# A change to a kernel

A Trainium2 kernel in raw Bass for eight cores. Each change is traced through the code before it is run; then its result is given, and at the end why.

## The reference

~~~python
import jax, jax.numpy as jnp
from jax import lax
import numpy as np
D_MODEL = 1024
BATCH = 4
SEQ = 4096
DEPTH = 4
CHUNK = 64
N_MEM = 256
N_BRANCH = 4
GROUPS = 4
GROUP_W = D_MODEL // 8
MIX_W = GROUPS * GROUP_W
SHORT_K = 3
POOL_WINDOWS = (2, 4, 8, 16)
SGU_BLOCK = 128
CONF_K = 31
D_FF = 2816
XA_HEADS = 4
XA_HEAD_DIM = D_MODEL // XA_HEADS
EPS = 1e-6
IN_COLS = 3 * MIX_W + MIX_W + 2 * MIX_W + 2 * MIX_W
IN_SPLITS = (MIX_W, 2 * MIX_W, 3 * MIX_W, 4 * MIX_W, 6 * MIX_W)
kernel_name = "hybrid_gated_conv_pool_sgu_conformer_block"
def rmsnorm(x, g):
    xf = x.astype(jnp.float32)
    y = xf * lax.rsqrt(jnp.mean(xf * xf, axis=-1, keepdims=True) + EPS)
    return (y * g.astype(jnp.float32)).astype(x.dtype)
def layernorm(x, g, b):
    xf = x.astype(jnp.float32)
    mu = jnp.mean(xf, axis=-1, keepdims=True)
    var = jnp.mean(jnp.square(xf - mu), axis=-1, keepdims=True)
    y = (xf - mu) * lax.rsqrt(var + EPS)
    return (y * g.astype(jnp.float32) + b.astype(jnp.float32)).astype(x.dtype)
def causal_depthwise_conv(x, w, b):
    k, c = w.shape
    y = lax.conv_general_dilated(x, w[:, None, :].astype(x.dtype), window_strides=(1,),
                                 padding=[(k - 1, 0)],
                                 dimension_numbers=('NWC', 'WIO', 'NWC'),
                                 feature_group_count=c)
    return y + b
def swiglu(h, w1, w3, w2):
    return (jax.nn.silu(h @ w1) * (h @ w3)) @ w2
def short_conv_mixer(xa, ba, ca, w, b):
    return ba * causal_depthwise_conv(ca * xa, w, b)
def pool_mixer(p, w_grp, scale):
    bsz, s, _ = p.shape
    pg = p.reshape(bsz, s, GROUPS, GROUP_W)
    pos = jnp.arange(1, s + 1, dtype=jnp.float32)
    outs = []
    for gi, win in enumerate(POOL_WINDOWS):
        xg = pg[:, :, gi].astype(jnp.float32)
        cs = jnp.cumsum(xg, axis=1)
        lag = jnp.pad(cs, ((0, 0), (win, 0), (0, 0)))[:, :s]
        mean = (cs - lag) / jnp.minimum(pos, float(win))[None, :, None]
        outs.append(mean - xg)
    pooled = jnp.stack(outs, axis=2).astype(p.dtype)
    mixed = jnp.einsum('bsgc,gcd->bsgd', pooled, w_grp)
    return mixed.reshape(bsz, s, MIX_W) * scale
def sgu_mixer(gc, ln_g, ln_b, ws, bs):
    bsz, s, _ = gc.shape
    gc = jax.nn.gelu(gc)
    u, v = jnp.split(gc, 2, axis=-1)
    v = layernorm(v, ln_g, ln_b)
    cidx = jnp.arange(SGU_BLOCK) // CHUNK
    mask = cidx[None, :] <= cidx[:, None]
    wm = jnp.where(mask[None], ws, jnp.zeros_like(ws))
    vb = v.reshape(bsz, s // SGU_BLOCK, SGU_BLOCK, GROUPS, GROUP_W)
    mixed = jnp.einsum('gij,bnjgc->bnigc', wm, vb) + bs.T[None, None, :, :, None]
    return u * mixed.reshape(bsz, s, MIX_W)
def conformer_conv_mixer(d, w, b, ln_g, ln_b):
    a, gate = jnp.split(d, 2, axis=-1)
    y = causal_depthwise_conv(a * jax.nn.sigmoid(gate), w, b)
    return jax.nn.silu(layernorm(y, ln_g, ln_b))
def memory_cross_attention(h, mem_n, wq, wk, wv, wo):
    bsz, s, _ = h.shape
    q = (h @ wq).reshape(bsz, s, XA_HEADS, XA_HEAD_DIM)
    k = (mem_n @ wk).reshape(bsz, -1, XA_HEADS, XA_HEAD_DIM)
    v = (mem_n @ wv).reshape(bsz, -1, XA_HEADS, XA_HEAD_DIM)
    scores = jnp.einsum('bshd,bmhd->bhsm', q.astype(jnp.float32), k.astype(jnp.float32))
    probs = jax.nn.softmax(scores * (XA_HEAD_DIM ** -0.5), axis=-1).astype(v.dtype)
    o = jnp.einsum('bhsm,bmhd->bshd', probs, v).reshape(bsz, s, D_MODEL)
    return o @ wo
def setup_inputs(seed: int = 0) -> dict:
    key = jax.random.key(seed)
    ks = iter(jax.random.split(key, 64))
    L, D = DEPTH, D_MODEL
    def w(shape, fan_in):
        return jax.random.normal(next(ks), shape, jnp.float32) * (fan_in ** -0.5)
    def gain(shape):
        return 1.0 + 0.05 * jax.random.normal(next(ks), shape, jnp.float32)
    def bias(shape, s=0.02):
        return s * jax.random.normal(next(ks), shape, jnp.float32)
    return {
        'x': jax.random.normal(next(ks), (BATCH, SEQ, D), jnp.float32),
        'mem': jax.random.normal(next(ks), (BATCH, N_MEM, D), jnp.float32),
        'ffn1_pre_g': gain((L, D)),
        'ffn1_post_g': gain((L, D)),
        'ffn1_w1': w((L, D, D_FF), D),
        'ffn1_w3': w((L, D, D_FF), D),
        'ffn1_w2': w((L, D_FF, D), D_FF),
        'mix_pre_g': gain((L, D)),
        'mix_post_g': gain((L, D)),
        'w_in': w((L, D, IN_COLS), D),
        'conv_a_w': w((L, SHORT_K, MIX_W), SHORT_K),
        'conv_a_b': bias((L, MIX_W)),
        'pool_w': w((L, GROUPS, GROUP_W, GROUP_W), GROUP_W),
        'pool_scale': gain((L, MIX_W)),
        'sgu_ln_g': gain((L, MIX_W)),
        'sgu_ln_b': bias((L, MIX_W)),
        'sgu_ws': w((L, GROUPS, SGU_BLOCK, SGU_BLOCK), SGU_BLOCK),
        'sgu_b': 1.0 + bias((L, GROUPS, SGU_BLOCK), 0.05),
        'conv_d_w': w((L, CONF_K, MIX_W), CONF_K),
        'conv_d_b': bias((L, MIX_W)),
        'conv_d_ln_g': gain((L, MIX_W)),
        'conv_d_ln_b': bias((L, MIX_W)),
        'w_branch': w((L, N_BRANCH, MIX_W, D), MIX_W),
        'w_gate': w((L, D, N_BRANCH * D), D),
        'b_gate': bias((L, N_BRANCH * D)),
        'w_o': w((L, D, D), D),
        'xa_pre_g': gain((L, D)),
        'xa_post_g': gain((L, D)),
        'mem_g': gain((L, D)),
        'xa_wq': w((L, D, D), D),
        'xa_wk': w((L, D, D), D),
        'xa_wv': w((L, D, D), D),
        'xa_wo': w((L, D, D), D),
        'ffn2_pre_g': gain((L, D)),
        'ffn2_post_g': gain((L, D)),
        'ffn2_w1': w((L, D, D_FF), D),
        'ffn2_w3': w((L, D, D_FF), D),
        'ffn2_w2': w((L, D_FF, D), D_FF),
    }
def reference(x, mem, ffn1_pre_g, ffn1_post_g, ffn1_w1, ffn1_w3, ffn1_w2,
              mix_pre_g, mix_post_g, w_in, conv_a_w, conv_a_b, pool_w, pool_scale,
              sgu_ln_g, sgu_ln_b, sgu_ws, sgu_b, conv_d_w, conv_d_b, conv_d_ln_g, conv_d_ln_b,
              w_branch, w_gate, b_gate, w_o,
              xa_pre_g, xa_post_g, mem_g, xa_wq, xa_wk, xa_wv, xa_wo,
              ffn2_pre_g, ffn2_post_g, ffn2_w1, ffn2_w3, ffn2_w2):
    bsz, s, _ = x.shape
    for l in range(DEPTH):
        h = rmsnorm(x, ffn1_pre_g[l])
        x = x + 0.5 * rmsnorm(swiglu(h, ffn1_w1[l], ffn1_w3[l], ffn1_w2[l]), ffn1_post_g[l])
        h = rmsnorm(x, mix_pre_g[l])
        z = h @ w_in[l]
        xa, ba, ca, p, gc, d = jnp.split(z, IN_SPLITS, axis=-1)
        y_a = short_conv_mixer(xa, ba, ca, conv_a_w[l], conv_a_b[l]) @ w_branch[l, 0]
        y_b = pool_mixer(p, pool_w[l], pool_scale[l]) @ w_branch[l, 1]
        y_c = sgu_mixer(gc, sgu_ln_g[l], sgu_ln_b[l], sgu_ws[l], sgu_b[l]) @ w_branch[l, 2]
        y_d = conformer_conv_mixer(d, conv_d_w[l], conv_d_b[l], conv_d_ln_g[l],
                                   conv_d_ln_b[l]) @ w_branch[l, 3]
        gates = jax.nn.sigmoid(h @ w_gate[l] + b_gate[l]).reshape(bsz, s, N_BRANCH, D_MODEL)
        merged = (gates[:, :, 0] * y_a + gates[:, :, 1] * y_b
                  + gates[:, :, 2] * y_c + gates[:, :, 3] * y_d)
        x = x + rmsnorm(merged @ w_o[l], mix_post_g[l])
        h = rmsnorm(x, xa_pre_g[l])
        mem_n = rmsnorm(mem, mem_g[l])
        xa_out = memory_cross_attention(h, mem_n, xa_wq[l], xa_wk[l], xa_wv[l], xa_wo[l])
        x = x + rmsnorm(xa_out, xa_post_g[l])
        h = rmsnorm(x, ffn2_pre_g[l])
        x = x + 0.5 * rmsnorm(swiglu(h, ffn2_w1[l], ffn2_w3[l], ffn2_w2[l]), ffn2_post_g[l])
    return x
~~~

## The kernel

This version passes the check below. Parts that the changes do not touch are left out, as marked.

~~~python
import contextlib
import numpy as np
import concourse.bass as bass
import concourse.mybir as mybir
from concourse.bass_utils import run_bass_kernel_spmd
F32 = mybir.dt.float32
BF16 = mybir.dt.bfloat16
I32 = mybir.dt.int32
AF = mybir.ActivationFunctionType
ALU = mybir.AluOpType
AX = mybir.AxisListType
NCORES = 8
# ... lines 13 to 16 left out
HALO = 256
TOK = OWN + HALO
GM = 768
NG = 3
# ... lines 21 to 26 stand in the diff
EPS = 1e-6
SLOT = 2048
NSLOT = 6
GRAN = 64
def rng(g, first):
    return max(g * GM, first), (g + 1) * GM
# ... lines 33 to 46 left out
def _items():
    it = []
    it += [(('f1_13', j), 2048) for j in range(NH)]
    it += [(('f1_2', c, h), 1408) for c in range(8) for h in range(2)]
    it += [('wsT', 512), ('poolw', 512)]
    it += [(('inD', j), 2048) for j in range(4)]
    it += [(('inCu', j), 2048) for j in range(2)]
    it += [(('inCv', j), 2048) for j in range(2)]
    it += [(('inB', j), 2048) for j in range(2)]
# ... lines 56 to 62 stand in the diff
    it += [(('f2_13', j), 2048) for j in range(NH)]
    it += [(('f2_2', c, h), 1408) for c in range(8) for h in range(2)]
    return it
ITEM_OFF = {}
# ... lines 67 to 71 left out
class Ctx:
# ... lines 73 to 115 left out
    def sbuf(self, name, shape, dt):
        self.space[name] = 's'
        return self.stack.enter_context(self.nc.sbuf_tensor(name, list(shape), dt))
# ... lines 119 to 225 left out
    def mm(self, groups):
        reads = []
        writes = []
        for out, pairs in groups:
            writes.append(out)
            for l, r in pairs:
                reads.append(l)
                reads.append(r)
        deps = self._deps(reads, writes)
        self._emit_waits('pe', deps)
        ins = None
        for out, pairs in groups:
            n = len(pairs)
            for i, (l, r) in enumerate(pairs):
                ins = self.nc.tensor.matmul(out, l, r, start=(i == 0), stop=(i == n - 1))
                self.nins += 1
        self.cnt['pe'] += 1
        us = sum(self.free(r) * 0.000417 + 0.0025 for _, pairs in groups for _, r in pairs)
        self.done['pe', self.cnt['pe']] = self._spend('pe', deps, us)
        ins.then_inc(self.sem['pe'], 1)
        self._record('pe', self.cnt['pe'], reads, writes)
# ... lines 247 to 276 left out
    def wait_all(self, e, sems):
        self._emit_waits(e, {s: self.cnt[s] for s in sems if self.cnt[s] > 0})
class Side:
    def __init__(self, k):
# ... lines 281 to 288 stand in the diff
        was, self.busy = self.busy, True
        try:
            t[1] = next(t[0])
        except StopIteration:
            self.tasks.remove(t)
        self.busy = was
    def _ready(self, t, slack):
        if t[1] is None:
            return True
        eng, aps = t[1]
        k = self.k
# ... lines 300 to 305 stand in the diff
            return
        for t in list(self.tasks):
            while t in self.tasks and not (t[2] is not None and t[2] in self.tasks) and self._ready(t, slack):
                self._piece(t)
    def finish(self, t):
        if t is None:
            return
        if t in self.tasks:
            self.finish(t[2])
        while t in self.tasks:
            self._piece(t)
class Buf:
    def __init__(self, t, words):
        self.t = t
        self.words = words
    def f32(self, off, n):
        assert off % 4 == 0 and off // 4 + n <= self.words, (off, n, self.words)
        return self.t[:, off // 4:off // 4 + n]
    def bf16(self, off, n):
        assert off % 4 == 0 and n % 2 == 0 and off // 4 + n // 2 <= self.words, (off, n, self.words)
        return self.t[:, off // 4:off // 4 + n // 2].bitcast(BF16)
def build_program(nlayers=DEPTH):
# ... lines 328 to 336 left out
    with contextlib.ExitStack() as st:
        k = Ctx(nc, st)
        side = Side(k)
# ... lines 340 to 347 left out
        biasT = k.sbuf("biasT", [128, 512], F32)
        wsT = k.sbuf("wsTs", [128, 512], BF16)
        poolw = k.sbuf("poolws", [128, 512], BF16)
        miscc = k.sbuf("misc_s", [128, 65 + 32], F32)
        identb = k.sbuf("identb", [128, 128], BF16)
        onesD = k.sbuf("onesD", [128, 128], BF16)
        ones512 = k.sbuf("ones512", [128, 128], BF16)
        ones1 = k.sbuf("ones1", [128, 128], BF16)
        frA = k.sbuf("frA", [128, 4, 2], F32)
        frB = k.sbuf("frB", [128, 4, 16], F32)
# ... lines 358 to 366 stand in the diff
        psi = {'n': 0, 'w': 0}
        held = []
        def PS(us=1.2):
            side.tick(0.5 * us)
            while len(held) > 4 and not side.busy:
                b = held[0]
                while b in held:
                    side._piece(holder[b])
            while psi['n'] % 8 in held:
                psi['n'] += 1
            i = psi['n'] % 8
            psi['n'] += 1
            return ps[i]
        bank = {p.name: i for i, p in enumerate(ps)}
        holder = {}
        def hold(*banks):
            held.extend(bank[p.name] for p in banks)
# ... lines 384 to 386 left out
        def release(p):
            held.remove(bank[p.name])
        def col(l, name, idx):
            o = COL[name] + idx
            return colt[l % 2][:, o:o + 1]
        def aps(*xs):
            return [x for x in xs if x is not None and not isinstance(x, (int, float))]
        def act(out, in_, func, bias=None, scale=None):
            kw = {}
            if bias is not None:
                kw['bias'] = bias
            if scale is not None:
                kw['scale'] = scale
            us = 0.19 + 0.00077 * k.free(in_) + (0.09 if aps(bias, scale) else 0.0)
            if func not in (AF.Copy, AF.Identity, AF.Square):
                tab = 'e' if func in (AF.Exp, AF.Ln) else func
                us += 1.28 if tab != k.table else 0.0
                k.table = tab
# ... lines 405 to 416 stand in the diff
        def stt(out, in0, scalar, in1, op0, op1):
            k.op('dve', lambda e: e.scalar_tensor_tensor(out=out, in0=in0, scalar=scalar, in1=in1, op0=op0, op1=op1),
                 aps(in0, scalar, in1), [out], dus(out))
        def vcopy(out, in_):
            k.op('dve', lambda e: e.tensor_copy(out=out, in_=in_), [in_], [out], dus(out))
        def vmemset(ap, val):
            k.op('dve', lambda e: e.memset(ap, val), (), [ap])
        def witem(l, name):
            off, ln = ITEM_OFF[name]
            s = psi['w'] % NSLOT
            psi['w'] += 1
            k.dma('pool', ssem[s], slots[s][:, 0:ln], ws_d[l, :, off:off + ln])
            return slots[s][:, 0:ln]
        def units(ap, nu, kc):
            return ap.rearrange("p (u k n) -> p u k n", u=nu, k=kc, n=128)
# ... lines 432 to 436 left out
        xb = [(g * GM + b0, bn) for g in range(NG) for b0, bn in split(GM)]
        for i, (t0, bn) in enumerate(xb):
            k.dma('sp', k.new_sem(f"xl{i}"), xT[:, :, t0:t0 + bn], x_d[:, :, t0:t0 + bn])
        vmemset(onesD[:, :], 1.0 / D)
        vmemset(ones512[:, :], 1.0 / 512)
        vmemset(ones1[:, :], 1.0)
        hmask = miscc[:, 0:1]
        pinv = miscc[:, 1:65].rearrange("p (g t) -> p g t", g=4)
        id32 = miscc[:, 65:97]
# ... lines 446 to 454 stand in the diff
            for c in range(8):
                yield 'a', [srcs[c]]
                act(q[:, c, 0:n], srcs[c], AF.Square)
            yield 'p', [q[:, c, 0:n] for c in range(8)]
            p = PS()
            k.mm([(p[:, 0:n], [(onesD[:, :], q[:, c, 0:n]) for c in range(8)])])
            act(rs[:, 0:n], p[:, 0:n], AF.Ln, bias=EPS, scale=1.0)
            act(rs[:, 0:n], rs[:, 0:n], AF.Exp, scale=-0.5)
        def pre_stats(lo, hi):
            for i, (b0, bn) in enumerate(split(hi - lo)):
# ... lines 465 to 478 left out
        outT = R1.f32(0, 8 * GM).rearrange("p (c t) -> p c t", c=8)
        def epi_block(l, x0, b0, bn, gname, coef, rs):
            yield from rstd_of([outT[:, c, b0:b0 + bn] for c in range(8)], bn, rs)
            for c in range(8):
                o = outT[:, c, b0:b0 + bn]
                xx = xT[:, c, x0:x0 + bn]
                yield 'd', [rs[:, 0:bn]]
                stt(o, o, col(l, gname, c), rs[:, 0:bn], ALU.mult, ALU.mult)
                stt(xx, o, coef, xx, ALU.mult, ALU.add)
        def epilogue(l, lo, hi, gname, coef):
            for i, (b0, bn) in enumerate(split(hi - lo)):
                yield from epi_block(l, lo + b0, b0, bn, gname, coef, rse[i])
# ... lines 491 to 493 left out
        def ffn_phase(l, pfx, pre, post, first, nxt):
            n = 0
            for g in range(NG):
                lo, hi = rng(g, first)
                BL = split(hi - lo)
                for j in range(NH):
                    wu = units(witem(l, (pfx + '_13', j)), 2, 8)
# ... lines 501 to 510 left out
                h_task = None
                if g < NG - 1:
                    h_task = norm_start(prenorm(l, *rng(g + 1, first), pre))
                elif nxt is not None:
                    h_task = norm_start(prenorm(nxt[0], *rng(0, nxt[1]), nxt[2]))
                for c in range(8):
                    w2 = [witem(l, (pfx + '_2', c, h)).rearrange("p (k n) -> p k n", n=128) for h in range(2)]
                    for b0, bn in BL:
                        p = PS(3.6)
                        k.mm([(p[:, 0:bn], [(w2[j // 11][:, j % 11, :], gT[:, j, b0:b0 + bn]) for j in range(NH)])])
# ... lines 521 to 547 stand in the diff
        def mixer_prelude(l):
            off, ln = ITEM_OFF['wsT']
            k.dma('pool', lsem['lwsT'], wsT[:, :], ws_d[l, :, off:off + ln])
# ... lines 551 to 555 left out
            yield 'd', [colt[l % 2][:, :]]
# ... lines 557 to 576 left out
        def mixer_group(l, g, nxt, prelude):
            lo, hi = rng(g, A_IN[l])
            os_, _ = rng(g, A_OUT[l])
# ... lines 580 to 582 left out
            OB = split(n)
            L = FR + n
            def zmm(unit, p0, pn):
                p = PS()
                k.mm([(p[:, 0:pn], [(unit[:, kc, :], hT[:, kc, p0 - lo:p0 - lo + pn]) for kc in range(8)])])
                return p
# ... lines 589 to 596 left out
            def replicate(j):
                r = rep[j]
                k.dma_batch('sp', rsem[j], [(r[32 * s:32 * s + 32, cg, 0:L - 1 - max(s, 3)],
                                             glu[j][32 * cg:32 * cg + 32, s + 1:L - max(s, 3) + s])
                                            for cg in range(4) for s in range(4)], [r[:, :, :]])
            nsg = 0
            for j in range(4):
                wu = units(witem(l, ('inD', j)), 2, 8)
                for b0, bn in zb:
                    p0 = z0 + b0
                    c0 = p0 - (os_ - FR)
                    p = zmm(wu[:, 1], p0, bn)
                    s = sig[nsg % 2]
                    nsg += 1
                    act(s[:, 0:bn], p[:, 0:bn], AF.Sigmoid)
# ... lines 612 to 618 stand in the diff
                for u in range(2):
                    for b0, bn in OB:
                        p = zmm(wu[:, u], os_ + b0, bn)
# ... lines 622 to 629 stand in the diff
                m = len(ts_)
                o = 32 * (i % 2)
                sm = lambda a, b: small[:, o + a:o + b]
                mv = sm(12, 12 + 2 * m)
# ... lines 634 to 645 stand in the diff
                         [sm(6 * q, 6 * q + 6)], [sm(12 + 2 * q, 14 + 2 * q)])
                yield 'd', [mv]
                ts(v, var, EPS, None, ALU.add)
                rsqrt_small(y, v, w)
# ... lines 650 to 658 stand in the diff
                          for c in range(4)])
                    hold(p2)
                    hold_for(chains[i], p2)
                    yield 'd', [p2[:, :]]
                    for c in range(4):
                        z = slice(c * 128, (c + 1) * 128)
                        stt(vt[:, z], p2[:, z], col(l, 'sgu_ln_g', c), biasT[:, z], ALU.mult, ALU.add)
                    release(p2)
                    a = max(os_, t * 128)
                    n_ = (t + 1) * 128 - a
                    f = 128 - n_
# ... lines 670 to 698 stand in the diff
                if q % 2 == 0:
                    wb = units(witem(l, ('inB', q // 2)), 2, 8)
                pb_ = pbuf[q % 2]
                for b0, bn in zb:
                    p0 = z0 + b0
# ... lines 704 to 713 stand in the diff
                sh = 1
                while sh < win:
                    f = FR - (win - 2 * sh)
                    tt(oth[:, f:L], cur[:, f:L], cur[:, f - sh:L - sh], ALU.add)
# ... lines 718 to 720 left out
                stt(po, cur[:, FR:L], 1.0 / win, pb_[:, FR:L], ALU.mult, ALU.subtract)
                if g == 0:
                    c = HALO - (os_ - FR)
                    t16 = small[:, 64:80]
                    tt(t16, cur[:, c:c + 16], pinv[:, q, :], ALU.mult)
                    tt(sB[:, q, c - FR:c - FR + 16], t16, pb_[:, c:c + 16], ALU.subtract)
                def fin(q=q):
                    for b0, bn in OB:
                        yield 'p', [sB[:, q, b0:b0 + bn]]
                        p = PS()
# ... lines 731 to 736 stand in the diff
                cx = cxs[j % 2]
                for b0, bn in zb:
                    p0 = z0 + b0
                    c0 = p0 - (os_ - FR)
                    p = zmm(wu[:, 0], p0, bn)
                    xs = xs_[nx % 2]
                    nx += 1
                    act(xs[:, 0:bn], p[:, 0:bn], AF.Copy)
                    p2 = zmm(wu[:, 1], p0, bn)
                    tt(cx[:, c0:c0 + bn], p2[:, 0:bn], xs[:, 0:bn], ALU.mult)
                fringe(cx, 2, frA[:, j, :])
                wu = units(witem(l, ('inAb', j)), 1, 8)
                for bi, (b0, bn) in enumerate(OB):
                    acc = accs[bi]
                    c0 = FR + b0
                    p = zmm(wu[:, 0], os_ + b0, bn)
                    act(acc[:, 0:bn], cx[:, c0:c0 + bn], AF.Identity,
                        scale=col(l, 'conv_a_w', 8 + j), bias=col(l, 'conv_a_b', j))
                    for tap in (1, 0):
                        s0 = c0 - 2 + tap
# ... lines 757 to 838 stand in the diff
        memt = RW.f32(0, 8 * NMEM).rearrange("p (c m) -> p c m", c=8)
        memn = R0.bf16(24576, 8 * NMEM).rearrange("p (c m) -> p c m", c=8)
        msq = R0.bf16(28672, 8 * NMEM).rearrange("p (c m) -> p c m", c=8)
        kT = RM.bf16(0, 8 * NMEM).rearrange("p (c m) -> p c m", c=8)
        vT = RM.bf16(4096, 8 * NMEM).rearrange("p (c m) -> p c m", c=8)
        Am = R0.bf16(0, 8192).rearrange("p (c m) -> p c m", c=8)
        Bm = R0.bf16(16384, 8192).rearrange("p (c d) -> p c d", c=8)
        pT = [RM.bf16(6144 * i, 8 * 384).rearrange("p (c t) -> p c t", c=8) for i in range(2)]
        ptile = [RW.bf16(2048 * i, 1024) for i in range(4)]
        def mem_norm(l):
            k.dma('sp', lsem['lmem'], RW.f32(0, 8 * NMEM), mem_d[:, :])
            yield 'd', [RW.f32(0, 8 * NMEM)]
            if l == 0:
                yield from rstd_of([memt[:, c, :] for c in range(8)], NMEM, mrs[:, :], msq)
            for c in range(8):
                yield 'd', [mrs[:, :]]
                stt(memn[:, c, :], memt[:, c, :], col(l, 'mem_g', c), mrs[:, :], ALU.mult, ALU.mult)
        def evict(i, out, in_):
            if i % 2:
                vcopy(out, in_)
# ... lines 859 to 864 stand in the diff
                    wu = units(witem(l, (nm, h)), 2, 8)
                    p = PS()
                    k.mm([(p[:, u * NMEM:(u + 1) * NMEM], [(wu[:, u, kc, :], memn[:, kc, :]) for kc in range(8)])
# ... lines 868 to 870 left out
            for h in range(4):
                wu = witem(l, ('wqT', h)).rearrange("p (e d) -> p e d", e=2)
                for dc in range(0, 8, 2):
                    p = PS()
# ... lines 875 to 879 left out
            for h in range(4):
                wu = witem(l, ('xo', h)).rearrange("p (e d) -> p e d", e=2)
# ... lines 882 to 888 left out
            def soft(i, p0, p1, tn, dst):
                o = 16 * i
                sm = lambda a, b: small[0:tn, o + a:o + b]
# ... lines 892 to 899 left out
                for h in range(4):
# ... lines 901 to 903 left out
                    act(pt[0:tn, h * 256:(h + 1) * 256], p[0:tn, (h % 2) * 256:(h % 2) * 256 + 256], AF.Exp,
                        bias=sm(4 + h, 5 + h), scale=1.0 / 16.0)
# ... lines 906 to 921 left out
                pp = PS()[:, :].bitcast(BF16).rearrange("p (c t) -> p c t", c=8)
# ... lines 923 to 927 left out
            def scores(n, b):
                g, b0, bn = b
                mine = []
                for t0 in range(0, bn, 128):
                    tn = min(128, bn - t0)
                    i = len(tiles) % 4
                    if len(tiles) >= 4:
                        side.finish(tiles[-4])
                    pp = []
                    for u in range(2):
                        p = PS()
                        k.mm([(p[0:tn, :], [(hT[:, kc, b0 + t0:b0 + t0 + tn], Am[:, kc, u * 512:(u + 1) * 512])
# ... lines 940 to 946 stand in the diff
                return mine
            def product(n, b, mine):
                g, b0, bn = b
                for t in mine:
                    side.finish(t)
                if n >= 2:
                    side.finish(eps[n - 2])
                o0 = (n % 2) * 384
                for c in range(8):
                    p = PS()
# ... lines 957 to 960 left out
            for g in range(NG):
                lo, hi = rng(g, A_OUT[l])
# ... lines 963 to 966 left out
            for n, b in enumerate(blocks):
                g = b[0]
                if n % 2 == 0:
                    side.finish(h_task)
                    h_task = None
# ... lines 972 to 978 left out
                if n % 2:
                    side.finish(st_task)
                    if g < NG - 1:
                        h_task = side.start(pre_apply(l, *rng(g + 1, A_OUT[l]), 'xa_pre'))
                    elif nxt is not None:
                        h_task = side.start(pre_apply(nxt[0], *rng(0, nxt[1]), nxt[2]))
                if before is not None:
                    product(*before)
# ... lines 987 to 992 stand in the diff
        PRE = {'ffn1': 'ffn1_pre', 'mix': 'mix_pre', 'xa': 'xa_pre', 'ffn2': 'ffn2_pre'}
        side.finish(norm_start(prenorm(0, *rng(0, A_IN[0]), 'ffn1_pre')))
        for i, (ph, l, first) in enumerate(phases):
# ... lines 996 to 999 left out
            if ph == 'ffn1':
                ffn_phase(l, 'f1', 'ffn1_pre', 'ffn1_post', first, nxt)
                prelude = side.start(mixer_prelude(l))
# ... lines 1003 to 1010 left out
        for t0, bn in xb:
# ... lines 1012 to 1019 left out
def _unit(W, s, kc):
    return W[:, s * 128:(s + 1) * 128].reshape(kc, 128, 128).transpose(1, 0, 2).reshape(128, kc * 128)
def _wide(W, kc):
    return W.reshape(kc, 128, W.shape[1]).transpose(1, 0, 2).reshape(128, kc * W.shape[1])
def _pack_layer(inp, l):
    f = lambda n: np.asarray(inp[n][l], dtype=np.float32)
    out = np.empty((128, WLEN), np.float32)
    def put(name, arr):
        off, ln = ITEM_OFF[name]
        assert arr.shape == (128, ln), (name, arr.shape, ln)
        out[:, off:off + ln] = arr
    cat = lambda *a: np.concatenate(a, 1)
# ... lines 1032 to 1041 left out
    for j in range(4):
        put(('inAxc', j), cat(cu(j * 128), cu(1024 + j * 128)))
        put(('inAb', j), cu(512 + j * 128))
        put(('inD', j), cat(cu(3072 + j * 128), cu(3584 + j * 128)))
    for j in range(2):
        put(('inB', j), cat(cu(1536 + 2 * j * 128), cu(1536 + (2 * j + 1) * 128)))
        put(('inCu', j), cat(cu(2048 + 2 * j * 128), cu(2048 + (2 * j + 1) * 128)))
        put(('inCv', j), _wide(win[j * 512:(j + 1) * 512, 2560:3072], 4))
    put('poolw', f('pool_w').transpose(1, 0, 2).reshape(128, 512))
    put('wsT', f('sgu_ws').transpose(2, 0, 1).reshape(128, 512))
# ... lines 1052 to 1059 stand in the diff
            put((nm, h), cat(_unit(W, 2 * h, 8), _unit(W, 2 * h + 1, 8)))
    wqT, xo = f('xa_wq').T, f('xa_wo')
    for h in range(4):
        put(('wqT', h), _wide(wqT[h * 256:(h + 1) * 256], 2))
        put(('xo', h), _wide(xo[h * 256:(h + 1) * 256], 2))
    return out
def _pack_cols(inp):
# ... lines 1067 to 1070 left out
    for l in range(DEPTH):
        b = l * NCOL
        def put(name, arr):
            cols[:, b + COL[name]:b + COL[name] + arr.shape[1]] = arr
# ... lines 1075 to 1128 left out
~~~

## The check

Each version is built for the chip and then run in the instruction-level simulator with its race detector on. The run must end, and the outputs must be finite and agree with the reference within bounds. A version can fail by a data race, a semaphore race, a deadlock, NaN or inf, wrong values, a read of memory that it has not written, or a refusal by the build. The simulator fills memory that was never written with NaN and refuses most reads of bytes that still belong to an earlier tile.

## Change 1, to the kernel above

~~~diff
--- before.py
+++ after.py
@@ -21,6 +21,9 @@
 A_IN = [0, 96, 128, 224]
 A_OUT = [96, 128, 224, 256]
 FR = 32
+PAIRS = ((2, 0), (1, 3))
+LAG = 4
+BEHIND = (8.0, 8.0, 4.0, 2.0)
 NMEM = 256
 DFF = 2816
 NH = DFF // 128
@@ -56,7 +59,8 @@
     for j in range(4):
         it += [(('inAxc', j), 2048), (('inAb', j), 1024)]
     for c in range(8):
-        it += [(('gate', c, h), 2048) for h in range(2)] + [(('branch', c), 2048)]
+        for h in range(2):
+            it += [(('gate', c, h), 2048), (('branch', c, h), 1024)]
     it += [(('wo', h), 2048) for h in range(4)]
     for n in ('wk', 'wv', 'wqT', 'xo'):
         it += [((n, h), 2048) for h in range(4)]
@@ -281,8 +285,8 @@
         self.k = k
         self.tasks = []
         self.busy = False
-    def start(self, gen, after=None):
-        t = [gen, None, after]
+    def start(self, gen, after=None, behind=0.0):
+        t = [gen, None, after, behind]
         self.tasks.append(t)
         return t
     def _piece(self, t):
@@ -300,6 +304,7 @@
         now = k.t['pe']
         if k.at(aps) > now + (0.0 if 'p' in eng else slack):
             return False
+        slack += t[3]
         return not (('a' in eng and k.t['act'] > now + slack) or ('d' in eng and k.t['dve'] > now + slack))
     def tick(self, slack=0.6):
         if self.busy:
@@ -358,9 +363,9 @@
         frD = k.sbuf("frD", [128, 4, FR], BF16)
         mrs = k.sbuf("mrs", [128, NMEM], F32)
         small = k.sbuf("small", [128, 96], F32)
-        R0 = Buf(k.sbuf("R0", [128, 34624 // 4], F32), 34624 // 4)
-        RM = Buf(k.sbuf("RM", [128, 12288 // 4], F32), 12288 // 4)
-        R1 = Buf(k.sbuf("R1", [128, 25024 // 4], F32), 25024 // 4)
+        R0 = Buf(k.sbuf("R0", [128, 34688 // 4], F32), 34688 // 4)
+        RM = Buf(k.sbuf("RM", [128, 12544 // 4], F32), 12544 // 4)
+        R1 = Buf(k.sbuf("R1", [128, 24576 // 4], F32), 24576 // 4)
         RN = Buf(k.sbuf("RN", [128, 12288 // 4], F32), 12288 // 4)
         RW = Buf(k.sbuf("RW", [128, 8192 // 4], F32), 8192 // 4)
         ps = [k.psum(f"ps{i}", [128, 512], F32) for i in range(8)]
@@ -405,12 +410,14 @@
             k.op('act', lambda e: e.activation(out=out, in_=in_, func=func, **kw), aps(in_, bias, scale), [out], us)
         def dus(ap):
             return 0.15 + 0.00106 * k.free(ap)
+        def bf(*aps):
+            return all(x.dtype == BF16 for x in aps)
         def tt(out, in0, in1, op):
             k.op('dve', lambda e: e.tensor_tensor(out=out, in0=in0, in1=in1, op=op), [in0, in1], [out], dus(out))
         def ts(out, in0, s1, s2, op0, op1=None):
             if s2 is None:
                 k.op('dve', lambda e: e.tensor_scalar(out=out, in0=in0, scalar1=s1, scalar2=None, op0=op0),
-                     aps(in0, s1), [out], dus(out))
+                     aps(in0, s1), [out], dus(out) * (0.55 if bf(out, in0) else 1.0))
             else:
                 k.op('dve', lambda e: e.tensor_scalar(out=out, in0=in0, scalar1=s1, scalar2=s2, op0=op0, op1=op1),
                      aps(in0, s1, s2), [out], dus(out))
@@ -446,9 +453,9 @@
         sq = RN.bf16(0, 8 * 384).rearrange("p (c t) -> p c t", c=8)
         rsb = [RN.f32(6144, 384), RN.f32(7680, 384)]
         rse = [RN.f32(9216, 384), RN.f32(10752, 384)]
-        norm = {'t': None}
+        norm = {'t': None, 'behind': 0.0}
         def norm_start(gen):
-            norm['t'] = side.start(gen, norm['t'])
+            norm['t'] = side.start(gen, norm['t'], norm['behind'])
             return norm['t']
         def rstd_of(srcs, n, rs, sq_=None):
             q = sq if sq_ is None else sq_
@@ -521,27 +528,28 @@
                         act(outT[:, c, b0:b0 + bn], p[:, 0:bn], AF.Copy)
                 side.finish(h_task)
                 norm_start(epilogue(l, lo, hi, post, 0.5))
-        sbr = [R0.bf16(o, 4 * GM).rearrange("p (c t) -> p c t", c=4) for o in (0, 6144, 12736, 18880)]
+        sbr = [R0.bf16(o, 4 * GM).rearrange("p (c t) -> p c t", c=4) for o in (0, 6400, 12800, 18944)]
         sA, sB, sC, sD = sbr
         ZL = FR + GM
-        glu = [R0.bf16(25024 + 1600 * i, ZL) for i in range(4)]
-        sig = [R0.f32(31424 + 1600 * i, 400) for i in range(2)]
+        glu = [R0.bf16(25088 + 1600 * i, ZL) for i in range(4)]
+        sig = [R0.f32(31488 + 1600 * i, 400) for i in range(2)]
         merged = RM.bf16(0, 8 * GM).rearrange("p (c t) -> p c t", c=8)
         yD = RM.f32(0, 4 * GM).rearrange("p (c t) -> p c t", c=4)
         rep = [b.bf16(o, 4 * (ZL - 4)).rearrange("p (c t) -> p c t", c=4)
-               for b, o in ((R0, 0), (R0, 6368), (R1, 0), (R1, 6368))]
+               for b, o in ((R0, 0), (R0, 6400), (RM, 6144), (R0, 0))]
         pbuf = [R1.f32(3200 * i, ZL) for i in range(2)]
         pta, ptb = R1.f32(6400, ZL), R1.f32(9600, ZL)
         xs_ = [R1.f32(1600 * i, 400) for i in range(2)]
         cxs = [R1.f32(3200 + 3200 * i, ZL) for i in range(2)]
         accs = [R1.f32(9600 + 1536 * i, 384) for i in range(2)]
-        vts = [R1.f32(12736 + 2048 * i, 512) for i in range(4)]
-        vns = [R1.bf16(20928 + 1024 * i, 512) for i in range(4)]
-        ybf = [R1.bf16(12800 + 768 * i, 384) for i in range(4)]
-        ysq = [R1.bf16(15872 + 768 * i, 384) for i in range(4)]
-        mean_sb, var_sb = R1.f32(18944, 384), R1.f32(20480, 384)
+        vts = [R1.f32(12800 + 2048 * i, 512) for i in range(5)]
+        vns = [R0.bf16(31488 + 1024 * i, 512) for i in range(3)]
+        ybf = [R0.bf16(25088 + 768 * i, 384) for i in range(4)]
+        ysq = [R0.bf16(28160 + 768 * i, 384) for i in range(4)]
+        mean_sb, var_sb = R0.f32(31232, 384), R0.f32(32768, 384)
         gsb = [R1.f32(1536 * i, 384) for i in range(3)]
-        macc, prod = R1.f32(4608, 384), R1.f32(6144, 384)
+        prod = R1.f32(4608, 384)
+        maccs = [[R1.f32(6144 + 1536 * (2 * i + b), 384) for b in range(2)] for i in range(LAG + 1)]
         wtap = RW.bf16(0, 4096).rearrange("p (j g q c) -> p j g q c", j=4, g=4, q=8)
         wsu = wsT[:, :].rearrange("p (g i) -> p g i", g=4)
         pwu = poolw[:, :].rearrange("p (g d) -> p g d", g=4)
@@ -612,7 +620,7 @@
                     p2 = zmm(wu[:, 0], p0, bn)
                     tt(glu[j][:, c0:c0 + bn], p2[:, 0:bn], s[:, 0:bn], ALU.mult)
                 fringe(glu[j], FR, frD[:, j, :])
-                if j < 2:
+                if j < 3:
                     replicate(j)
             for jj in range(2):
                 wu = units(witem(l, ('inCu', jj)), 2, 8)
@@ -622,8 +630,6 @@
                         act(sC[:, 2 * jj + u, b0:b0 + bn], p[:, 0:bn], AF.Gelu_apprx_tanh)
             side.finish(norm['t'])
             side.finish(prelude)
-            replicate(2)
-            replicate(3)
             wv = [witem(l, ('inCv', h)).rearrange("p (k n) -> p k n", k=4) for h in range(2)]
             chains = {}
             def gate_pair(ts_, i, banks):
@@ -634,12 +640,12 @@
                 mean, var = (mv.rearrange("p (t q) -> p t q", q=2)[:, :, q] for q in range(2))
                 v, y, w, nb = sm(16, 16 + m), sm(18, 18 + m), sm(20, 20 + m), sm(22, 22 + m)
                 for q in range(m):
-                    vt = vts[2 * (i % 2) + q]
+                    vt = vts[(2 * i + q) % 5]
                     yield 'a', [banks[q][:, :]]
                     act(vt, banks[q][:, :], AF.Gelu_apprx_tanh)
                     release(banks[q])
                 for q in range(m):
-                    vt = vts[2 * (i % 2) + q]
+                    vt = vts[(2 * i + q) % 5]
                     yield 'd', [vt]
                     k.op('dve', lambda e: e.bn_stats(out=sm(6 * q, 6 * q + 6), in_=vt), [vt], [sm(6 * q, 6 * q + 6)], 0.69)
                     k.op('dve', lambda e: e.bn_aggr(out=sm(12 + 2 * q, 14 + 2 * q), in_=sm(6 * q, 6 * q + 6)),
@@ -650,9 +656,11 @@
                 stt(nb, mean, -1.0, y, ALU.mult, ALU.mult)
                 for q in range(m):
                     yield 'a', [nb]
-                    act(vns[2 * (i % 2) + q], vts[2 * (i % 2) + q], AF.Identity, bias=sm(22 + q, 23 + q), scale=sm(18 + q, 19 + q))
+                    if q and i:
+                        side.finish(chains[i - 1])
+                    act(vns[(2 * i + q) % 3], vts[(2 * i + q) % 5], AF.Identity, bias=sm(22 + q, 23 + q), scale=sm(18 + q, 19 + q))
                 for q in range(m):
-                    t, vt, vn = ts_[q], vts[2 * (i % 2) + q], vns[2 * (i % 2) + q]
+                    t, vt, vn = ts_[q], vts[(2 * i + q) % 5], vns[(2 * i + q) % 3]
                     yield 'p', [vn]
                     p2 = PS()
                     k.mm([(p2[:, c * 128:(c + 1) * 128], [(vn[:, c * 128:(c + 1) * 128], wsu[:, c, :])])
@@ -670,29 +678,36 @@
                     dst = sC[:, :, a - os_:a - os_ + n_]
                     tt(dst, vt.rearrange("p (g i) -> p g i", g=4)[:, :, f:128], dst, ALU.mult)
             def v_pair(ts_, i):
-                side.finish(chains.get(i - 2))
                 banks = []
                 for t in ts_:
                     p = PS()
+                    if banks:
+                        side.finish(chains.get(i - 2))
                     c0 = t * 128 - lo
                     k.mm([(p[:, :], [(hT[:, kc, c0:c0 + 128], wv[kc // 4][:, kc % 4, :]) for kc in range(8)])])
                     hold(p)
                     banks.append(p)
-                chains[i] = side.start(gate_pair(ts_, i, banks))
+                chains[i] = side.start(gate_pair(ts_, i, banks), behind=BEHIND[0])
                 hold_for(chains[i], *banks)
             def conv(j):
                 r = rep[j]
+                banks = []
                 for b0, bn in OB:
                     p = PS()
                     k.mm_striped(8, [p[32 * c:32 * c + 32, 0:bn] for c in range(4)],
                                  [[wtap[:, j, c, q, :] for c in range(4)] for q in range(8)],
                                  [[r[:, c, 4 * q + b0:4 * q + b0 + bn] for c in range(4)] for q in range(8)])
+                    hold(p)
+                    banks.append(p)
+                for p, (b0, bn) in zip(banks, OB):
+                    release(p)
                     act(yD[:, j, b0:b0 + bn], p[:, 0:bn], AF.Identity, bias=col(l, 'conv_d_b', j))
             tiles = list(range(os_ // 128, hi // 128))
             for i in range(0, len(tiles), 2):
                 v_pair(tiles[i:i + 2], i // 2)
-            for j in range(4):
-                conv(j)
+            conv(0)
+            replicate(3)
+            conv(1)
             wb = None
             ch_b = []
             for q in range(4):
@@ -704,10 +719,6 @@
                     c0 = p0 - (os_ - FR)
                     p = zmm(wb[:, q % 2], p0, bn)
                     act(pb_[:, c0:c0 + bn], p[:, 0:bn], AF.Copy)
-                if q == 0:
-                    for t in chains.values():
-                        side.finish(t)
-                    lnd = side.start(d_norm(l, OB, n))
                 fringe(pb_, 16, frB[:, q, :])
                 win = 2 << q
                 cur, oth = pb_, pta
@@ -731,6 +742,13 @@
                         k.mm([(p[:, 0:bn], [(pwu[:, q, :], sB[:, q, b0:b0 + bn])])])
                         act(sB[:, q, b0:b0 + bn], p[:, 0:bn], AF.Copy, scale=col(l, 'pool_scale', q))
                 ch_b.append(side.start(fin()))
+            conv(2)
+            conv(3)
+            for t in chains.values():
+                side.finish(t)
+            lnd = []
+            for b0, bn in OB:
+                lnd.append(side.start(d_norm(l, b0, bn), lnd[-1] if lnd else None, BEHIND[2]))
             nx = 0
             for j in range(4):
                 wu = units(witem(l, ('inAxc', j)), 2, 8)
@@ -757,82 +775,87 @@
                         stt(acc[:, 0:bn], cx[:, s0:s0 + bn], col(l, 'conv_a_w', 4 * tap + j), acc[:, 0:bn],
                             ALU.mult, ALU.add)
                     tt(sA[:, j, b0:b0 + bn], p[:, 0:bn], acc[:, 0:bn], ALU.mult)
-            for t in ch_b:
-                side.finish(t)
-            ng = 0
-            for c in range(8):
-                gw = [units(witem(l, ('gate', c, h)), 2, 8) for h in range(2)]
-                bw = units(witem(l, ('branch', c)), 4, 4)
-                if c == 4:
+            ng = [0]
+            def merge(c, h):
+                gw = units(witem(l, ('gate', c, h)), 2, 8)
+                bw = units(witem(l, ('branch', c, h)), 2, 4)
+                for bi, (b0, bn) in enumerate(OB):
+                    m = maccs[c % (LAG + 1)][bi][:, 0:bn]
+                    for i, b in enumerate(PAIRS[h]):
+                        p = zmm(gw[:, i], os_ + b0, bn)
+                        s = gsb[ng[0] % 3]
+                        ng[0] += 1
+                        act(s[:, 0:bn], p[:, 0:bn], AF.Sigmoid, bias=col(l, 'b_gate', b * 8 + c))
+                        if b == 1:
+                            for t in ch_b:
+                                side.finish(t)
+                        if b == 3:
+                            side.finish(lnd[bi])
+                        p2 = PS()
+                        k.mm([(p2[:, 0:bn], [(bw[:, i, kc, :], sbr[b][:, kc, b0:b0 + bn]) for kc in range(4)])])
+                        if h == 0 and i == 0:
+                            tt(m, p2[:, 0:bn], s[:, 0:bn], ALU.mult)
+                        else:
+                            tt(prod[:, 0:bn], p2[:, 0:bn], s[:, 0:bn], ALU.mult)
+                            tt(merged[:, c, b0:b0 + bn] if h and i else m, m, prod[:, 0:bn], ALU.add)
+            for step in range(8 + LAG):
+                if step == 5:
                     if g < NG - 1:
                         st_task = norm_start(pre_stats(*rng(g + 1, A_IN[l])))
                     else:
                         st_task = norm_start(pre_stats(*rng(0, nxt[1])))
-                for b0, bn in OB:
-                    for i, b in enumerate((2, 1, 0, 3)):
-                        p = zmm(gw[b // 2][:, b % 2], os_ + b0, bn)
-                        s = gsb[ng % 3]
-                        ng += 1
-                        act(s[:, 0:bn], p[:, 0:bn], AF.Sigmoid, bias=col(l, 'b_gate', b * 8 + c))
-                        if b == 3:
-                            side.finish(lnd)
-                        p2 = PS()
-                        k.mm([(p2[:, 0:bn], [(bw[:, b, kc, :], sbr[b][:, kc, b0:b0 + bn]) for kc in range(4)])])
-                        if i == 0:
-                            tt(macc[:, 0:bn], p2[:, 0:bn], s[:, 0:bn], ALU.mult)
-                        else:
-                            tt(prod[:, 0:bn], p2[:, 0:bn], s[:, 0:bn], ALU.mult)
-                            o = macc[:, 0:bn] if i < 3 else merged[:, c, b0:b0 + bn]
-                            tt(o, macc[:, 0:bn], prod[:, 0:bn], ALU.add)
+                if step < 8:
+                    merge(step, 0)
+                if step >= LAG:
+                    merge(step - LAG, 1)
             side.finish(st_task)
             if g < NG - 1:
                 h_task = side.start(pre_apply(l, *rng(g + 1, A_IN[l]), 'mix_pre'))
             else:
                 h_task = side.start(pre_apply(nxt[0], *rng(0, nxt[1]), nxt[2]))
                 mem_task = side.start(mem_norm(l))
-            for h in range(4):
-                wu = units(witem(l, ('wo', h)), 2, 8)
-                for u in range(2):
-                    for b0, bn in OB:
-                        p = PS()
-                        k.mm([(p[:, 0:bn], [(wu[:, u, kc, :], merged[:, kc, b0:b0 + bn]) for kc in range(8)])])
-                        act(outT[:, 2 * h + u, b0:b0 + bn], p[:, 0:bn], AF.Copy)
-            side.finish(h_task)
+            wus = [units(witem(l, ('wo', h)), 2, 8) for h in range(4)]
+            for bi, (b0, bn) in enumerate(OB):
+                for c in range(8):
+                    p = PS()
+                    k.mm([(p[:, 0:bn], [(wus[c // 2][:, c % 2, kc, :], merged[:, kc, b0:b0 + bn]) for kc in range(8)])])
+                    act(outT[:, c, b0:b0 + bn], p[:, 0:bn], AF.Copy)
+                if bi == 0:
+                    side.finish(h_task)
+                norm_start(epi_block(l, os_ + b0, b0, bn, 'mix_post', 1.0, rse[bi]))
             if g == NG - 1:
                 side.finish(mem_task)
-            norm_start(epilogue(l, os_, hi, 'mix_post', 1.0))
-        def d_norm(l, OB, n):
-            for b0, bn in OB:
-                for j in range(4):
-                    y = yD[:, j, b0:b0 + bn]
-                    yield 'ad', [y]
-                    vcopy(ybf[j][:, 0:bn], y)
-                    act(ysq[j][:, 0:bn], y, AF.Square)
-                yield 'p', [x[j][:, 0:bn] for x in (ybf, ysq) for j in range(4)]
-                pm = PS()
-                k.mm([(pm[:, 0:bn], [(ones512[:, :], ybf[j][:, 0:bn]) for j in range(4)])])
-                pq = PS()
-                k.mm([(pq[:, 0:bn], [(ones512[:, :], ysq[j][:, 0:bn]) for j in range(4)])])
-                mean, var = mean_sb[:, 0:bn], var_sb[:, 0:bn]
-                act(mean, pm[:, 0:bn], AF.Copy)
-                tt(var, mean, mean, ALU.mult)
-                tt(var, pq[:, 0:bn], var, ALU.subtract)
-                ts(var, var, 0.0, None, ALU.max)
-                yield 'a', [var]
-                act(var, var, AF.Ln, bias=EPS, scale=1.0)
-                act(var, var, AF.Exp, scale=-0.5)
-                for j in range(4):
-                    y = yD[:, j, b0:b0 + bn]
-                    yield 'd', [mean]
-                    tt(y, y, mean, ALU.subtract)
-                for j in range(4):
-                    y = yD[:, j, b0:b0 + bn]
-                    yield 'd', [var]
-                    tt(y, y, var, ALU.mult)
-                for j in range(4):
-                    y = yD[:, j, b0:b0 + bn]
-                    yield 'a', [y]
-                    act(sD[:, j, b0:b0 + bn], y, AF.Silu, scale=col(l, 'conv_d_ln_g', j), bias=col(l, 'conv_d_ln_b', j))
+        def d_norm(l, b0, bn):
+            for j in range(4):
+                y = yD[:, j, b0:b0 + bn]
+                yield 'ad', [y]
+                vcopy(ybf[j][:, 0:bn], y)
+                act(ysq[j][:, 0:bn], y, AF.Square)
+            yield 'p', [x[j][:, 0:bn] for x in (ybf, ysq) for j in range(4)]
+            pm = PS()
+            k.mm([(pm[:, 0:bn], [(ones512[:, :], ybf[j][:, 0:bn]) for j in range(4)])])
+            pq = PS()
+            k.mm([(pq[:, 0:bn], [(ones512[:, :], ysq[j][:, 0:bn]) for j in range(4)])])
+            mean, var = mean_sb[:, 0:bn], var_sb[:, 0:bn]
+            act(mean, pm[:, 0:bn], AF.Copy)
+            tt(var, mean, mean, ALU.mult)
+            tt(var, pq[:, 0:bn], var, ALU.subtract)
+            ts(var, var, 0.0, None, ALU.max)
+            yield 'a', [var]
+            act(var, var, AF.Ln, bias=EPS, scale=1.0)
+            act(var, var, AF.Exp, scale=-0.5)
+            for j in range(4):
+                y = yD[:, j, b0:b0 + bn]
+                yield 'd', [mean]
+                tt(y, y, mean, ALU.subtract)
+            for j in range(4):
+                y = yD[:, j, b0:b0 + bn]
+                yield 'd', [var]
+                tt(y, y, var, ALU.mult)
+            for j in range(4):
+                y = yD[:, j, b0:b0 + bn]
+                yield 'a', [y]
+                act(sD[:, j, b0:b0 + bn], y, AF.Silu, scale=col(l, 'conv_d_ln_g', j), bias=col(l, 'conv_d_ln_b', j))
         def mixer_phase(l, nxt, prelude):
             for g in range(NG):
                 mixer_group(l, g, nxt, prelude)
@@ -859,6 +882,7 @@
             else:
                 act(out, in_, AF.Copy)
         def xattn_phase(l, nxt):
+            norm['behind'] = BEHIND[3]
             ne = 0
             for nm, dst in (('wk', kT), ('wv', vT)):
                 for h in range(4):
@@ -940,7 +964,7 @@
                                             for kc in range(8)])])
                         hold(p)
                         pp.append(p)
-                    t = side.start(soft(i, pp[0], pp[1], tn, pT[n % 2][:, :, t0:t0 + tn]))
+                    t = side.start(soft(i, pp[0], pp[1], tn, pT[n % 2][:, :, t0:t0 + tn]), behind=BEHIND[1])
                     hold_for(t, *pp)
                     tiles.append(t)
                     mine.append(t)
@@ -987,6 +1011,7 @@
                 before = (n, b, mine)
             product(*before)
             side.finish(h_task)
+            norm['behind'] = 0.0
         phases = []
         for l in range(nlayers):
             phases += [('ffn1', l, A_IN[l]), ('mix', l, A_IN[l]), ('xa', l, A_OUT[l]), ('ffn2', l, A_OUT[l])]
@@ -1052,8 +1077,8 @@
     wg, wb = f('w_gate'), f('w_branch')
     for c in range(8):
         for h in range(2):
-            put(('gate', c, h), cat(_unit(wg, 2 * h * 8 + c, 8), _unit(wg, (2 * h + 1) * 8 + c, 8)))
-        put(('branch', c), cat(*[_unit(wb[b], c, 4) for b in range(4)]))
+            put(('gate', c, h), cat(*[_unit(wg, b * 8 + c, 8) for b in PAIRS[h]]))
+            put(('branch', c, h), cat(*[_unit(wb[b], c, 4) for b in PAIRS[h]]))
     for nm, src in (('wo', 'w_o'), ('wk', 'xa_wk'), ('wv', 'xa_wv')):
         W = f(src)
         for h in range(4):
~~~

### Trace

1. Hunks in order.
- Constants: `PAIRS`, `LAG = 4`, `BEHIND`.
- Items: `branch` is split into two items of 1024, each beside its gate half.
- `Side`: a fourth task field `behind` widens the engine test in `_ready`.
- Buffers: R0 34688, RM 12544, R1 24576.
- `ts` cost estimate only, with new `bf`. `norm_start` passes `behind`.
- New offsets: sbr, glu, sig, rep (2 in RM, 3 on rep 0's bytes), vts (5), vns (3, in R0), ybf/ysq/mean/var (R0), maccs (10).
- `replicate(2)` moves into the inD loop, and `replicate(3)` follows `conv(0)`.
- `gate_pair` slots go modulo 5 and 3, with a nested finish. `v_pair` moves its finish. `conv` holds two banks.
- conv(2) and conv(3) follow the pool loop. `d_norm` is one task per block.
- The merge is lagged, wo goes block by block, and packing follows PAIRS.
- Cross-attention gets `behind` values.

2. Packing. Before, one c took 2*2048+2048 = 6144; now 2*(2048+1024) = 6144. `_unit(wb[b], c, 4)` is 512 wide, so two make 1024 for `units(..., 2, 4)`. Gate unit `b * 8 + c` matches bias column `b * 8 + c`, and both producer and consumer use PAIRS. Every name read is put.

3. Space and extents. The growth is 64 + 256 - 448 = -128 bytes per partition.
- R0: sA 0-6144, sB 6400-12544, sC 12800-18944, sD 18944-25088, glu 25088-31488, sig 31488-34688.
- A rep is 4*796*2 = 6368 bytes: rep0 0-6368, rep1 6400-12768 (below sC), rep2 RM 6144-12512, rep3 R0 0-6368.
- vts end at 12800+5*2048 = 23040, maccs at 6144+15360 = 21504, vns at 34560, var at 34304. outT is exactly 24576.
All fit and start on multiples of 4, as `Buf` asserts.

4. Does an overlapping buffer get written before its last read is issued? rep3 replaces rep0 after `conv(0)`, whose matmuls are already recorded as reads. conv(1) reads rep1 before the pool loop writes sB. sA (inA loop) is written after conv(3). Pool `fin` tasks touch sB from 6400, above rep3's 6368. The ranges do not cross.

5. Does conv(2) destroy its own input? yD row 2 occupies RM 6144-9216, which is inside rep2. Both blocks' `mm_striped` are issued and held before the loop `for p, (b0, bn) in zip(banks, OB)` writes yD. yD rows 0 and 1 end at 6144, and row 3 is written after conv(2). The double hold is what makes this safe.

6. These conv banks get no `hold_for`. Can `PS` look up `holder[held[0]]` for one? The lookup needs more than four held banks. At conv's second PS, chains 1 and 2 may hold four input banks, all older than conv's, so held[0] is theirs. Banks held after conv's are p2 banks, one per chain, so a conv bank at the front sees at most a few others. After the second hold no PS occurs before release. Each release precedes its act, but nothing allocates in between.

7. `v_pair`: `p = PS()` comes before `side.finish(chains.get(i - 2))`, and p is not yet held. For i=2 the finish of chain 0 takes at most two p2 banks. Held then are chain 1's two and banks[0], so five are free including p, and the ring advances past p by two without wrapping. At that PS the held count can be 5, and held[0] belongs to chain 0, whose holder is set. The bank is not handed out twice.

8. Slots with six tiles. vns: chain 0 uses 0,1; chain 1 uses 2,0; chain 2 uses 1,2. Chain 1 at q=1 first runs `side.finish(chains[i - 1])`. Chain 2's slot 1 follows the finish of chain 0 in v_pair, and its slot 2 follows the finish of chain 1. vts 0,1 | 2,3 | 4,0 is likewise covered. Nested finishing goes only to a lower index, so no generator re-enters itself.

9. What if the last pair has one tile? For l=1 (os_=128) and l=2 (224), g=0 gives tiles 1..5, so pair 2 is tile 5 alone. `if banks` is never true, and chain 0 is not forced to finish. Chain 2 shares `small` offset 0 and vns slot 1 with chain 0. Overtaking would make wrong numbers, since the tracker orders accesses only as issued.

10. Can chain 2 overtake? Tasks are walked in list order. Estimated PE time is 8*0.216 = 1.7 us a tile. Pair 0 ends near 3.5, its gelus near 4.1, its stats near 5.1, and its small DVE ops near 7.6. The PS of pair 2 ticks near 6.9, just too early for chain 0's two Identity acts; they are issued at the next PS, near 8.6, where chain 0 stands before chain 2 in the list. A DVE backlog over about 2 us, left by `side.finish(norm['t'])` or the prelude, could delay this, and `behind=8.0` permits it. Even so, m=1 overwrites only the q=0 cells, whose reader is tile 1 (tokens 128-255, all in the 256 halo). Slot 1 of vns (tile 2, real tokens) would need chain 2's whole statistics path to beat chain 0's ready matmul. The backlog and the prelude's body are partly left out. This stays a possible fault, not a shown one.

11. `replicate(2)` now writes RM before `side.finish(prelude)`. RM's earlier `merged` readers are the issued wo matmuls. The norm tasks use RN, R1 and xT. The prelude's lines 557 to 576 are left out, so any RM scratch there cannot be judged.

12. Chains beside the pool loop: pbuf/pta/ptb end at 12800, where vts start. t16 uses small 64-80, while the chains stay below 56. `d_norm` overwrites glu and vns bytes only after conv(3) and after every chain is finished. replicate(3)'s glu[3] read is already issued.

13. Merge. At step 4, merge(4,0) fills slot 4 and merge(0,1) reads slot 0; step 5 refills slot 0 afterwards; steps 8 to 11 only drain. `ch_b` finishes before b==1 reads sB. For bi=0 only lnd[0] is finished when merged[0, block 0] writes RM 0-768; yD row 0 block 1 starts at 1536 and so is untouched. With shorter blocks, 2*bn stays below 4*bn. For bi=1, lnd[1] finishes first, then all yD is free. The lnd tasks share ybf and mean but are chained by `after`.

14. wo holds four items of six slots. Block 0's epilogue touches outT block 0 while block 1's acts write the other columns. `h_task` finishes before the epilogue starts, and pre_apply reads another token group. `rse[bi]` is separate, and sq is ordered through the norm chain. mem_norm's R0 bytes start at 24576, and sD has been read by then. The VectorE and ScalarE operands are of the same kinds as before. PSUM reuse goes through the same recorded dependencies, which matters because the Trainium skill, page PSUM, says collisions go by bank and quadrant.

15. Weighing. No certain fault was found. The riskiest new access is conv(2) writing yD over rep2, closed by holding both banks before `act(yD[:, j, ...])`. The residual risks are the lone-tile pair, which would give wrong values, and the hidden prelude. The forecast is that the version should pass.

Verdict before the run: it passes the check (chance of passing: 79 in 100).

### Result

The version passed the check.

## Why change 1 passed

A near version produced NaN or inf:

~~~text
NonfiniteError: RM has 72 nan elements, 0.17578125%
~~~

From that version to this one:

~~~diff
--- before.py
+++ after.py
@@ -692,4 +692,5 @@
             def conv(j):
                 r = rep[j]
+                banks = []
                 for b0, bn in OB:
                     p = PS()
@@ -697,4 +698,8 @@
                                  [[wtap[:, j, c, q, :] for c in range(4)] for q in range(8)],
                                  [[r[:, c, 4 * q + b0:4 * q + b0 + bn] for c in range(4)] for q in range(8)])
+                    hold(p)
+                    banks.append(p)
+                for p, (b0, bn) in zip(banks, OB):
+                    release(p)
                     act(yD[:, j, b0:b0 + bn], p[:, 0:bn], AF.Identity, bias=col(l, 'conv_d_b', j))
             tiles = list(range(os_ // 128, hi // 128))
~~~

The easiest place to break is `conv(2)`. The change moves `rep[2]` to `(RM, 6144)`, so it fills RM bytes 6144 to 12512. `yD` row 2 fills 6144 to 9216 of the same buffer.

With blocks of 384, block 0's `act(yD[:, j, b0:b0 + bn], ...)` writes fp32 over 6144 to 7680. Block 1 reads the first group of `rep[2]` at 6912 to 7736. The new lines `hold(p)`, `banks.append(p)` and the second loop put both blocks' `mm_striped` before either `act`, and the holds keep the first bank from being handed out.

The near version differs only in those lines. It writes block 0 first, so block 1 multiplies fp32 halves read as bf16, and some patterns are NaN. Its message names RM: 72 elements at 0.17578125% is 72 of 40960, or 128 by 320. That fits a 128-partition access 320 elements wide; `split` is not printed, so which group it belongs to stays open. The accesses were recorded in the order issued, so they were ordered, and the bad data came from that order.

The old kernel had `rep[2]` in R1, and its `rep[0]` and `rep[1]` in R0, all away from `yD`. The rule, that every read of the old bytes is issued before the write over them, comes from the code. The message supports it.

On a chip. No chip run of this version is shown, and a pass in the simulator leaves that open.

The trace in hindsight. The forecast was right. Step 5 decided it: it found row 2 of `yD` inside `rep[2]` and named the double hold as what makes that safe. Step 6 rightly checked that the unregistered holds cannot reach `holder[b]`.



Step 10 leans on timing estimates. Its halo remark is also weak comfort, because at layer 1 tokens 128 to 255 still feed layer 2, whose `A_IN` is 128. Steps 10 and 11 rest partly on left-out lines. The pass shows, for the simulated run, no harm beyond the check's bounds from the hidden prelude's use of RM or from the lone-tile pair; other schedules of the builder's estimates are not run.

To carry over. When a change places a convolution's input in the buffer that receives its output, compare the byte ranges block by block and check that every block's matmul is issued, with its PSUM bank kept, before the first eviction writes.
